# A change to a kernel

A Trainium2 kernel in Tile. Each change is traced through the code before it is run; then its result is given, and at the end why.

## The inputs

From the reference program:

~~~python
D_MODEL = 1024
BATCH = 1
SEQ = 1024
DEPTH = 2
PLE_DIM = 256
N_EVEN = (DEPTH + 1) // 2
N_ODD = DEPTH // 2
S5_WIDTH = D_MODEL // 2
S5_GROUP = 16
S5_GROUPS = S5_WIDTH // S5_GROUP
S5_STATE = 64
SB_HEAD_DIM = 64
SB_HEADS = (D_MODEL // 2) // SB_HEAD_DIM
SB_WIDTH = SB_HEADS * SB_HEAD_DIM
MIX_WIDTH = S5_WIDTH + SB_WIDTH
IN_WIDTH = S5_WIDTH + 3 * SB_WIDTH
Q_BLOCK = 128
POOL_WINDOWS = (2, 4, 8, 16)
POOL_GROUP = D_MODEL // len(POOL_WINDOWS)
D_FF = 4 * D_MODEL
EPS = 1e-6
DT_MIN = 1e-3
DT_MAX = 1e-1
kernel_name = "hybrid_s5_stickbreak_pool_trunk"
_first_inputs = setup_inputs
_narrow_inputs = setup_inputs
~~~

The reference program's inputs, by name, type and shape:

~~~text
x: float32 [1, 1024, 1024]
p: float32 [2, 1, 1024, 256]
ln_mix_even: float32 [1, 1024]
w_in_even: float32 [1, 1024, 2048]
s5_lambda_re: float32 [1, 32, 64]
s5_lambda_im: float32 [1, 32, 64]
s5_log_dt: float32 [1, 32]
s5_b_re: float32 [1, 32, 64, 16]
s5_b_im: float32 [1, 32, 64, 16]
s5_c_re: float32 [1, 32, 16, 64]
s5_c_im: float32 [1, 32, 16, 64]
s5_d: float32 [1, 512]
s5_w_glu: float32 [1, 512, 512]
sb_q_gain: float32 [1, 64]
sb_k_gain: float32 [1, 64]
w_out_even: float32 [1, 1024, 1024]
ln_mix_odd: float32 [1, 1024]
pool_w: float32 [1, 4, 256, 256]
pool_scale: float32 [1, 1024]
ln_mlp: float32 [2, 1024]
w_mlp_up: float32 [2, 1024, 4096]
w_mlp_down: float32 [2, 4096, 1024]
ln_ple: float32 [2, 1024]
w_ple_gate: float32 [2, 1024, 1024]
w_ple_up: float32 [2, 256, 1024]
~~~

## The kernel

This version passes the check below. Parts that the changes do not touch are left out, as marked.

~~~python
import itertools
import math
from contextlib import ExitStack
import numpy as np
import concourse.bass as bass
import concourse.tile as tile
from concourse import mybir
from concourse.masks import make_identity
F32 = mybir.dt.float32
F32R = mybir.dt.float32r
BF16 = mybir.dt.bfloat16
I32 = mybir.dt.int32
AF = mybir.ActivationFunctionType
ALU = mybir.AluOpType
PSUM = bass.MemoryType.PSUM
P = 128
SEQ = 1024
HT = 512
EPS = 1e-6
LN2_HI = 0.693359375
LN2_LO = -2.12194440e-4
PIO2_1 = 1.5703125
PIO2_2 = 4.837512969970703125e-4
PIO2_3 = 7.549789948768648e-8
MAGIC = 12582912.0
NEG = -1.0e30
CST, CST_N = {}, 0
# ... lines 28 to 30 left out
GAIN_N = 62
G_EVEN, G_ODD, G_POOL, G_MLP, G_PLE = 0, 8, 16, (24, 32), (40, 48)
class Kern:
    def __init__(self, ctx, tc, A):
        self.tc, self.nc, self.A = tc, tc.nc, A
        self.sb = ctx.enter_context(tc.tile_pool(name="sb", bufs=1))
        self.hi = ctx.enter_context(tc.tile_pool(name="hi", bufs=1))
        self.ps = ctx.enter_context(tc.tile_pool(name="ps", bufs=1, space=PSUM))
        self.bufs = dict(t2=3, acc=2, u=26, at=8, wq=4, r0=1, r1=1, wr=2, wh=8, mm=2, z=2, b=2, av=1, st=1)
        self.n = 0
    def t(self, shape, tag, dt=F32, name=None, bufs=None):
        self.n += 1
        if bufs is None:
            bufs = self.bufs.get(tag, 1)
        pool = self.sb if tag in ("u", "at", "wh") else self.hi
        return pool.tile(shape, dt, tag=tag, name=f"{name or tag}_{self.n}", bufs=bufs)
    def u(self, shape, name, dt=F32):
        return self.t(shape, "u", dt, name)
    def a(self, shape, name, dt=F32):
        return self.t(shape, "at", dt, name)
    def p(self, shape, tag, dt=F32):
        self.n += 1
        return self.ps.tile(shape, dt, tag=tag, name=f"{tag}_{self.n}", bufs=self.bufs[tag])
    def const(self, shape, name, dt=F32):
        return self.hi.tile(shape, dt, tag="c_" + name, name=name, bufs=1)
    def consts(self):
        nc, A, v = self.nc, self.A, self.nc.vector
# ... lines 58 to 76 left out
    def s5_block(self):
        self.blk = [[self.t([P, 1024], "wh", name="s5blk"), 0] for _ in range(4)]
    def s5t(self, shape, dt=F32):
        n = int(np.prod(shape[1:]))
        b = next(b for b in self.blk if b[1] + n <= 1024)
        ap = b[0][0:shape[0], b[1]:b[1] + n]
        b[1] += n
        if dt != F32:
            ap = ap.bitcast(dt)
        if len(shape) > 2:
            names = "abcd"[:len(shape) - 1]
            ap = ap.rearrange(f"p ({' '.join(names)}) -> p {' '.join(names)}", **dict(zip(names, shape[1:])))
        return ap
    def s5_small(self, name):
        if name not in self.small:
            self.small[name] = self.s5t([P, 16])
        return self.small[name]
# ... lines 94 to 113 left out
        k, r, r2, ps, pc, m, m1 = (self.s5_small(f"sc{i}") for i in range(7))
# ... lines 115 to 145 left out
    def s5_params(self):
        nc, A = self.nc, self.A
# ... lines 148 to 166 left out
        S = self.s5_small
# ... lines 168 to 178 left out
        AR, AI = AR2[:, :, 0, :], AI2[:, :, 0, :]
# ... lines 180 to 276 left out
        for lo in (0, 4):
# ... lines 278 to 285 left out
    def s5_pass(self, gt):
# ... lines 287 to 289 left out
        Y = self.Y[gt]
# ... lines 291 to 318 left out
        M = self.a([P, 8, P], "M")
# ... lines 320 to 325 left out
        VT = self.t([P, 8, P], "wq", name="VT")
# ... lines 327 to 341 left out
        U = self.a([P, 8, P], "U")
        for hb in range(2):
            pt = self.p([P, 4, P], "z")
            for i in range(4):
                nc.tensor.transpose(pt[:, i], uT[:, 4 * hb + i].rearrange("p r h -> p (r h)"), self.ident)
            nc.scalar.copy(out=U[:, 4 * hb:4 * hb + 4], in_=pt)
        yield
        co, si = tab[:, 0], tab[:, 1]
        V = []
        for ri in range(2):
            pv = self.p([P, 4, P], "z")
            for gl in range(8):
                m, g2 = gl // 2, gl % 2
                nc.tensor.matmul(pv[64 * g2:64 * g2 + 64, m], VT[:, 2 * m + ri, 64 * g2:64 * g2 + 64], U[:, gl],
                                 start=True, stop=True)
            V.append(pv)
        yield
        tt = lambda e, o, a, b, op: e.tensor_tensor(out=o, in0=a, in1=b, op=op)
        W, S = (self.t([P, 2, 4, P], "wq", name=nm) for nm in "WS")
        for ri in range(2):
# ... lines 362 to 365 left out
            for m in range(4):
                v.tensor_tensor_scan(out=S[:, ri, m], data0=self.mag8[:, 4 * gt + m:4 * gt + m + 1].to_broadcast([P, P]),
                                     data1=a[:, m], initial=0.0, op0=ALU.mult, op1=ALU.add)
            yield
        X = self.a([P, 2, 4, P], "X")
# ... lines 371 to 379 left out
        py = [self.p([P, 4, P], "z") for _ in range(2)]
# ... lines 381 to 390 left out
            nc.scalar.copy(out=yT[:, :, g2::2, :].rearrange("p t g h -> p g t h"),
                           in_=py[g2].rearrange("p g (t h) -> p g t h", h=16))
        yield
        for hb in range(2):
            pt = self.p([P, 4, P], "z")
            for i in range(4):
                nc.tensor.transpose(pt[:, i], yT[:, 4 * hb + i].rearrange("p g h -> p (g h)"), self.ident)
            self.last_y = nc.scalar.copy(out=Y[:, 4 * hb:4 * hb + 4, :], in_=pt)
        yield
    def split(self, src, hi, lo, hi_eng="a", lo_eng="v"):
        nc = self.nc
        if hi_eng == "a":
            nc.scalar.copy(out=hi, in_=src)
        else:
            nc.vector.tensor_copy(out=hi, in_=src)
        e = nc.vector if lo_eng == "v" else nc.gpsimd
        e.tensor_tensor(out=lo, in0=src, in1=hi.bitcast(F32), op=ALU.subtract)
    def act(self, K, name, tag="u"):
        out = []
        for k in range(0, K, 2):
            tg = tag if isinstance(tag, str) else tag[k // 2]
            hi, lo = (self.t([P, 2, HT], tg, F32R, name + e) for e in "hl")
            out += [(hi[:, i, :], lo[:, i, :]) for i in range(2)]
        return out
    def wload(self, src, K, tags=("wr", "wh"), hi_eng="a"):
        raw = self.t([P, 1024], tags[0], name="wr")
        hi, lo = (self.t([P, 1024], tags[1], F32R, name="w") for _ in range(2))
        self.nc.sync.dma_start(out=raw, in_=src)
        self.split(raw, hi, lo, hi_eng)
        return tuple(t.rearrange("p (k n) -> p k n", k=K) for t in (hi, lo))
    def gemm(self, ps, w, m, x, first=True, last=True, turn=0, going=False):
        K = len(x)
        cs = slice(m * P, (m + 1) * P)
        for n in range(K):
            k = (n + turn) % K
            (wh, wl), (xh, xl) = (w[0][:, k, cs], w[1][:, k, cs]), x[k]
            for i, (a, b) in enumerate(((wh, xh), (wl, xh), (wh, xl))):
                self.nc.tensor.matmul(ps, a, b, start=(first and n == 0 and i == 0),
                                      stop=(last and n == K - 1 and i == 2), skip_group_check=going)
    def gemm_wide(self, ps, w, x):
        for k in range(8):
            xh, xl = x[k]
            for i in range(3):
                for p, (wh, wl) in zip(ps, w):
                    a, b = ((wh, xh), (wl, xh), (wh, xl))[i]
                    self.nc.tensor.matmul(p, a[:, k], b, start=(k == 0 and i == 0), stop=(k == 7 and i == 2))
    def norm_add(self, hf, x, add_eng):
        nc = self.nc
        if self.acc[hf] is None:
            self.acc[hf] = self.t([P, HT], "acc")
            nc.scalar.activation(out=self.acc[hf], in_=x, func=AF.Square)
        else:
            sq = self.t([P, HT], "t2", name="sq")
            nc.scalar.activation(out=sq, in_=x, func=AF.Square)
            e = nc.vector if add_eng == "v" else nc.gpsimd
            e.tensor_tensor(out=self.acc[hf], in0=self.acc[hf], in1=sq, op=ALU.add)
    def rsqrt(self, ps, n, out):
        nc, v = self.nc, self.nc.vector
        a = self.t([P, HT], "t2", name="ra")
        nc.scalar.activation(out=a, in_=ps, func=AF.Ln, bias=self.eps, scale=1.0 / n)
        nc.scalar.activation(out=out, in_=a, func=AF.Exp, scale=-0.5)
        nc.scalar.activation(out=a, in_=out, func=AF.Square)
        v.scalar_tensor_tensor(out=a, in0=ps, scalar=n * EPS, in1=a, op0=ALU.add, op1=ALU.mult)
        v.tensor_scalar(out=a, in0=a, scalar1=-0.5 / n, scalar2=1.5, op0=ALU.mult, op1=ALU.add)
        v.tensor_tensor(out=out, in0=out, in1=a, op=ALU.mult)
    def norm_end(self, hf):
        ps = self.p([P, HT], "st")
        self.nc.tensor.matmul(ps, self.ones, self.acc[hf], start=True, stop=True)
        self.r[hf] = self.t([P, HT], f"r{hf}")
        self.rsqrt(ps, 1024.0, self.r[hf])
    def order(self, ins, after):
        if after is not None:
            self.tc.add_manual_dep(ins.ins, after.ins.name, mybir.DependencyInfo(
                mybir.DependencyClass.NoSync, mybir.DependencyReason.DATA), reason="order")
    def gained(self, x, gcol, hi, lo):
        g = self.gain[:, gcol:gcol + 1]
        self.nc.scalar.activation(out=hi, in_=x, func=AF.Copy, scale=g)
        self.nc.vector.scalar_tensor_tensor(out=lo, in0=x, scalar=g, in1=hi.bitcast(F32), op0=ALU.mult, op1=ALU.subtract)
    def plain(self, hf, k, x, out):
        if self.open[hf] % 8 == 0:
            self.acc[hf] = None
        self.open[hf] += 1
        g = self.gain[:, G_PLE[1] + k:G_PLE[1] + k + 1]
        self.nc.scalar.activation(out=out, in_=x, func=AF.Copy, scale=g)
        self.norm_add(hf, x, "v")
    def final(self, hf, k, x, gcol, add_eng="v", tag="u"):
        if self.open[hf] % 8 == 0:
            self.acc[hf], self.xg[hf] = None, self.act(8, "xg", tag)
        self.open[hf] += 1
        self.gained(x, gcol + k, *self.xg[hf][k])
        self.norm_add(hf, x, add_eng)
    def load_x(self, hf, after=None):
        x = []
        for k in range(0, 8, 2):
            t = self.u([P, 2, HT], "x")
            self.order(self.nc.sync.dma_start(out=t, in_=self.A["x"][hf][:, k:k + 2, :]), after)
            x += [t[:, 0, :], t[:, 1, :]]
        return x
    def proj_u(self):
        nc = self.nc
        self.gain = self.const([P, GAIN_N], "gain")
        nc.sync.dma_start(out=self.gain[:, 0:60], in_=self.A["gain"])
        x = [[self.u([P, 2, HT], "x") for _ in range(4)] for hf in range(2)]
        load = lambda hf, k: nc.sync.dma_start(out=x[hf][k], in_=self.A["x"][hf][:, 2 * k:2 * k + 2, :])
        w = [[self.t([P, 1024], tag, dt) for tag, dt in (("wr", F32), ("at", F32R), ("at", F32R))] for _ in range(2)]
        def wpart(i, b):
            raw, hi, lo = (t[:, b * HT:(b + 1) * HT] for t in w[i])
            nc.sync.dma_start(out=raw, in_=self.A["w_in"][i][:, b * HT:(b + 1) * HT])
            self.split(raw, hi, lo)
        for k in range(4):
            if k == 0:
# ... lines 502 to 506 left out
                continue
            load(0, k)
            for i in range(2):
                self.final(0, 2 * k + i, x[0][k][:, i, :], G_EVEN, "g")
        w = [tuple(t.rearrange("p (k n) -> p k n", k=8) for t in hl[1:]) for hl in w]
        for j in (2, 3):
            w.append(self.wload(self.A["w_in"][j], 8, ("wr", ("at", "wq")[j - 2])))
        self.consts()
        for k in range(4):
            load(1, k)
        ps = [self.p([P, HT], tag) for tag in "zzbb"]
        self.gemm_wide(ps[0:2], w[0:2], self.xg[0])
        self.norm_end(0)
        self.gemm_wide(ps[2:4], w[2:4], self.xg[0])
        for k in range(8):
            self.final(1, k, x[1][k // 2][:, k % 2, :], G_EVEN, "v")
        for j in range(4):
            self.put_u(0, j, ps[j])
        for j in range(4):
            ps = self.p([P, HT], "mm")
            self.gemm(ps, w[j], 0, self.xg[1])
            if j == 0:
                self.norm_end(1)
            self.put_u(1, j, ps)
            yield
    def proj(self, hf, m0, put, ws):
        for j in range(4):
            ps = self.p([P, HT], "mm")
            self.gemm(ps, next(ws), 0, self.xg[hf])
            put(hf, j, ps)
            yield
    def ahead(self, n, loads):
        ready = [load() for load in loads[:n]]
        for i in range(len(loads)):
            yield ready.pop(0)
            if i + n < len(loads):
                ready.append(loads[i + n]())
    def put_u(self, hf, j, ps):
        sp = lambda x: x.rearrange("p (c t) -> p c t", t=8)
        self.nc.vector.tensor_tensor(out=self.Y[j][:, :, 64 * hf:64 * hf + 64].rearrange("p t c -> p c t"),
                                     in0=sp(ps), in1=sp(self.r[hf]), op=ALU.mult)
    def qk_dst(self, which, hf, j):
        return (self.k if which else self.q)[hf][j // 2][:, j % 2, :]
    def put_qk(self, which, hf, j, ps):
        nc, v = self.nc, self.nc.vector
        if j == 0:
            self.sqs = []
# ... lines 554 to 556 left out
        nc.scalar.activation(out=sq, in_=d, func=AF.Square)
        self.sqs.append(sq)
        if j == 3:
            self.st = self.p([P, HT], "st")
            for i, sq in enumerate(self.sqs):
                nc.tensor.matmul(self.st[32 * i:32 * i + 32], self.sel, sq, start=True, stop=True)
        if j == 3:
# ... lines 564 to 566 left out
            nc.scalar.copy(out=hi, in_=r)
            v.scalar_tensor_tensor(out=r4, in0=hi.bitcast(F32), scalar=self.gain[:, 59:60], in1=r, op0=ALU.mult, op1=ALU.subtract)
            for i in range(4):
                pb = self.p([P, HT], "b")
# ... lines 571 to 573 left out
    def put_v(self, hf, j, ps):
        nc = self.nc
        t = self.t([P, HT], "t2", name="vT")
        nc.vector.tensor_tensor(out=t, in0=ps, in1=self.r[hf], op=ALU.mult)
        pt = self.p([P, 4, P], "b")
        for i in range(4):
            nc.tensor.transpose(pt[:, i], t[:, i * P:(i + 1) * P], self.ident)
        nc.scalar.copy(out=self.v[2 * hf + j // 2][:, :, j % 2 * P:j % 2 * P + P], in_=pt)
    def attention(self):
        nc, v = self.nc, self.nc.vector
        self.av = [[], []]
        units = [(hf, pair, i, hs) for hf in range(2) for pair in range(4) for i in range(4)
                 for hs in (((0, 1),), ((0,), (1,)))[hf]]
        state = {}
        banks = itertools.cycle("z"), itertools.cycle(("z", "z", "st"))
        def scores(new):
            hf, pair, i, _ = new[0]
            N = (4 * hf + i + 1) * P
            heads = []
            for unit in new:
                W = len(unit[3]) * N
# ... lines 595 to 613 left out
        def softplus(unit):
            zs, na, rz, N = state[unit]
            nc.scalar.activation(out=na, in_=na, func=AF.Exp)
            nc.scalar.activation(out=na, in_=na, func=AF.Ln, bias=1.0)
            for n in range(len(unit[3])):
                rev = slice((n + 1) * N - 1, n * N - 1 if n else None, -1)
                v.tensor_tensor_scan(out=rz[:, rev], data0=na[:, rev], data1=rz[:, rev], initial=0.0, op0=ALU.add, op1=ALU.add)
        def weights(unit):
            zs, na, rz, N = state[unit]
            v.tensor_tensor(out=zs, in0=zs, in1=rz, op=ALU.subtract)
            nc.scalar.activation(out=zs, in_=zs, func=AF.Exp)
        def turned(unit):
            zs, wT, _, N = state[unit]
            n_all = len(unit[3]) * N // P
            for k0 in range(0, n_all, 4):
                k1 = min(n_all, k0 + 4)
                pt = self.p([P, HT], "b")
                for kb in range(k0, k1):
                    nc.tensor.transpose(pt[:, (kb - k0) * P:(kb - k0 + 1) * P], zs[:, kb * P:(kb + 1) * P], self.ident)
                nc.scalar.copy(out=wT[:, k0 * P:k1 * P], in_=pt[:, 0:(k1 - k0) * P])
        def values(done):
            hf, pair, i, _ = done[0]
            nk = 4 * hf + i + 1
# ... lines 637 to 641 left out
            for kb in range(nk):
                for o in range(2):
                    cs = slice(pair % 2 * P + o * 64, pair % 2 * P + o * 64 + 64)
                    w, at = (wT[0], o * nk + kb) if len(wT) == 1 else (wT[o], kb)
                    nc.tensor.matmul(self.avp[64 * o:64 * o + 64, i * P:(i + 1) * P], self.v[kb // 4 * 2 + pair // 2][:, kb % 4, cs],
                                     w[:, at * P:(at + 1) * P], start=(kb == 0), stop=(kb == nk - 1))
            if i == 3:
                self.split(self.avp, *self.av[hf][pair])
        for n in range(len(units) + 4):
            back = lambda lag: units[n - lag] if 0 <= n - lag < len(units) else (None, None, None, None)
            if back(4)[0] == 0:
                values([back(4)])
# ... lines 654 to 668 left out
    def glu(self):
# ... lines 670 to 675 left out
        yield
        w = [self.wload(self.A["w_glu"][i], 4) for i in range(2)]
        sp = lambda x: x.rearrange("p (t c) -> p t c", t=8)
        e = [self.u([P, 8, P], "e") for _ in range(4)]
        for hf in range(2):
# ... lines 681 to 684 left out
            for m in range(4):
                ps = self.p([P, HT], "mm")
                self.gemm(ps, w[m // 2], m % 2, Yp)
                nc.scalar.activation(out=e[m][:, :, cs], in_=sp(ps), func=AF.Exp, scale=-1.0)
                if hf == 1:
                    nc.scalar.activation(out=e[m], in_=e[m], func=AF.Ln, bias=1.0)
                    nc.scalar.activation(out=e[m], in_=e[m], func=AF.Exp, scale=-1.0)
                    nc.vector.tensor_tensor(out=self.Y[m], in0=self.Y[m], in1=e[m], op=ALU.mult)
                yield
    def out_s5(self, hf, h, last=False):
        mix = self.act(4, "mix")
        for m in range(4):
            nat = lambda x: x.rearrange("p (c t) -> p t c", t=8)
            self.split(self.Y[m][:, :, 64 * hf:64 * hf + 64], *(nat(x) for x in mix[m]))
        yield from self.w_out(0, hf, mix, h, last)
    def w_out(self, part, hf, mix, h, last=False, tag="wh"):
        for n in range(8):
            if n % 2 == 0:
                w = self.wload(self.A["w_out"][4 * part + n // 2], 4, ("wr", tag))
            ps = self.p([P, HT], "mm")
            self.gemm(ps, w, n % 2, mix)
            self.nc.vector.tensor_tensor(out=h[n], in0=h[n], in1=ps, op=ALU.add)
            if last:
                self.final(hf, n, h[n], G_MLP[0], "v")
            yield
    def mlp(self, i, f, halves, h, tag="at"):
        nc, v = self.nc, self.nc.vector
        load = lambda m: self.wload(self.A["w_up"][i, 4 * f + m], 8)
        n_up = 2 if tag == "wh" else 4
        up = [load(m) for m in range(n_up)]
        hid = {}
        for hf in halves:
            x = self.xg[hf]
            hid[hf] = self.act(4, "hid", tag)
            for m in range(4):
                ps = self.p([P, HT], "mm")
                self.gemm(ps, up[m], 0, x)
                if self.r[hf] is None:
                    self.norm_end(hf)
                hi, lo = hid[hf][m]
                t = self.t([P, HT], "t2", name="relu")
                v.scalar_tensor_tensor(out=t, in0=ps, scalar=0.0, in1=self.r[hf], op0=ALU.max, op1=ALU.mult)
                nc.scalar.activation(out=hi, in_=t, func=AF.Square)
                nc.scalar.activation(out=t, in_=t, func=AF.Square)
                v.tensor_tensor(out=lo, in0=t, in1=hi.bitcast(F32), op=ALU.subtract)
                if m + n_up < 4:
                    up.append(load(m + n_up))
                yield
        dn = None
        for hf in halves:
            for m in range(8):
                ps = self.p([P, HT], "mm")
                if m % 2 == 0:
                    dn = self.wload(self.A["w_down"][i, 4 * f + m // 2], 4)
                self.gemm(ps, dn, m % 2, hid[hf])
                v.tensor_tensor(out=h[hf][m], in0=h[hf][m], in1=ps, op=ALU.add)
                yield
    def order7(self, i, f, nm, h, xq):
        A, H = self.A, {}
        up, down = {}, {}
        for a in range(2):
            for b in range(2):
                if nm == 2:
                    up[a, b] = [A["w_up"][i, 4 * f + 2 * a + b]]
                    down[a, b] = [A["w_down"][i, 4 * f + 2 * b + a]]
                else:
                    up[a, b] = [A["w_up"][i, 4 * f + 4 * a + 2 * b + j] for j in range(2)]
                    down[a, b] = [A["w_down"][i, 4 * f + 4 * b + 2 * j + a] for j in range(2)]
        H = {}
        U = dict(order=(1, 2, 5, 6, 7, 3, 4), src=up, K=4, T=nm, prep=self.prep_x, X=xq, put=self.put_up, H=H, nm=nm)
        D = dict(order=(1, 5, 6, 7, 3, 4, 2), src=down, K=nm, T=4, prep=self.prep_h, H=H, put=self.put_down, h=h, nm=nm)
        return [U, D]
    TAGS7 = {(0, 0): "wq", (0, 1): "u", (1, 0): "wq", (1, 1): "wr"}
    def load7(self, ph, *quads):
        q = ph.setdefault("q", {})
        for ab in quads:
            q[ab] = []
            for src in ph["src"][ab]:
                t = self.t([P, 1024], self.TAGS7[ab], name="q7")
                self.nc.sync.dma_start(out=t, in_=src)
                q[ab].append(t)
    def wsplit7(self, raws):
        out = []
        for x in raws:
            hi, lo = (self.t([P, 1024], "wh", F32R, name="w") for _ in range(2))
            self.split(x, hi, lo)
            out.append((hi, lo))
        return out
    def comb(self, o, a, b, op, eng="v"):
        (self.nc.vector if eng == "v" else self.nc.gpsimd).tensor_tensor(out=o, in0=a, in1=b, op=op)
    def prep_w(self, ph, n):
        q = ph["q"]
        q11, q12, q21, q22 = q[0, 0], q[0, 1], q[1, 0], q[1, 1]
        to, a, b, op = {5: (q21, q21, q22, ALU.add), 6: (q11, q21, q11, ALU.add), 7: (q21, q11, q22, ALU.subtract),
                        3: (q11, q11, q12, ALU.add)}.get(n, ((), (), (), None))
        for z in zip(to, a, b):
            self.comb(*z, op)
        return self.wsplit7({1: q11, 2: q12, 5: q21, 6: q11, 7: q21, 3: q11, 4: q22}[n])
# ... lines 783 to 795 left out
    def pair7(self, nm):
        return tuple(self.t([P, 2, HT], "at", F32R, nm + e) for e in "hl")
    def less(self, o, a, b):
        self.nc.vector.scalar_tensor_tensor(out=o, in0=a, scalar=-1.0, in1=b, op0=ALU.mult, op1=ALU.subtract)
    def prep_x(self, ph, n):
        x11, x21, x22, t2 = ph["X"]
# ... lines 802 to 814 left out
    def prep_x_gate(self, ph, n):
        x11, x21, x22, t2 = ph["X"]
        out = []
        for j in range(2):
            hi, lo = self.pair7("xs")
            if n in (1, 6, 2, 3):
                self.split({1: x11, 6: t2, 2: x21, 3: x22}[n][j], hi, lo)
            else:
                a, b = {5: (x22, t2), 7: (t2, x11), 4: (t2, x21)}[n]
                for e in range(2):
                    t = self.t([P, HT], "t2", name="xt")
                    self.comb(t, a[j][:, e, :], b[j][:, e, :], ALU.subtract)
                    self.split(t, hi[:, e, :], lo[:, e, :])
            out += [(hi[:, e, :], lo[:, e, :]) for e in range(2)]
        return out
    def prep_h(self, ph, n):
        H = ph["H"]
        h11, h12, h21, h22 = (H.get(ab) for ab in ((0, 0), (0, 1), (1, 0), (1, 1)))
        src = {1: h11, 5: h11, 6: h11, 2: h21, 7: h12, 3: h22, 4: h11}[n]
        out = []
        for j in range(ph["nm"] // 2):
            if n in (5, 7):
                a, b = {5: (h11, h12), 7: (h22, h12)}[n]
                self.comb(src[j], a[j], b[j], ALU.subtract)
            elif n in (6, 4):
                self.less(h11[j], h11[j], {6: h22, 4: h21}[n][j])
# ... lines 841 to 844 left out
    def put_up(self, ph, n, t, ps):
        nc, v = self.nc, self.nc.vector
        H = ph["H"]
        add = lambda x: v.tensor_tensor(out=x, in0=x, in1=ps, op=ALU.add)
        def tile(a, b):
            if t == 0 and (a, b) not in H:
                H[a, b] = [self.u([P, 2, HT], "H") for _ in range(ph["nm"] // 2)]
            return H[a, b][t // 2][:, t % 2, :]
        def end(x, src, sign):
            nc.scalar.activation(out=x, in_=src, func=AF.Relu, scale=sign)
            nc.scalar.activation(out=x, in_=x, func=AF.Square)
        if n == 1:
            nc.scalar.copy(out=tile(0, 0), in_=ps)
        elif n == 5:
            nc.scalar.copy(out=tile(1, 1), in_=ps)
        elif n == 6:
            nc.scalar.copy(out=tile(0, 1), in_=ps)
        elif n == 4:
            end(tile(1, 0), ps, -1.0)
        else:
            a, b, sign = {2: (0, 0, 1.0), 7: (1, 1, -1.0), 3: (0, 1, 1.0)}[n]
            x = tile(a, b)
            add(x)
            end(x, x, sign)
    def gate(self, ph, n, part, x, bank):
        nc, v = self.nc, self.nc.vector
        H = ph["H"]
        done = {6: (0, 1), 1: (0, 0), 7: (1, 1), 4: (1, 0)}.get(n)
        pu = {}
        def fetch():
            a, hf = done[0], 1 - done[1]
            for src, key, make in ((self.A["w_pu"][1, a], ("w", a), self.u), (self.A["p"][1, hf], ("p", hf), self.a)):
                if self.held.get(key[0], (None,))[0] != key:
                    raw = self.t([P, 1024], "wq", name="pl")
                    nc.sync.dma_start(out=raw, in_=src)
                    hi, lo = (make([P, 1024], "pl", F32R) for _ in range(2))
                    self.split(raw, hi, lo)
                    self.held[key[0]] = key, (hi, lo)
        def embed():
            w, e = (tuple(y.rearrange("p (k n) -> p k n", k=2) for y in self.held[key][1]) for key in "wp")
            for t in range(4):
                pu[t] = bank()
                self.gemm(pu[t], w, t, [tuple(y[:, k, :] for y in e) for k in range(2)])
        def tile(a, b, t):
            if (a, b) not in H:
                H[a, b] = [self.u([P, 2, HT], "H") for _ in range(2)]
            return H[a, b][t // 2][:, t % 2, :]
        def put(t, ps):
# ... lines 893 to 900 left out
            elif n == 6:
                to((1, 1), (1, 1))
                self.comb(tile(0, 1, t), tile(0, 1, t), tile(1, 1, t), ALU.add)
                to((1, 0), (1, 0))
            elif n == 7:
                to((1, 0), (1, 0))
                to((1, 1), (1, 1))
            if done:
                m, hf = 4 * done[0] + t, 1 - done[1]
                y, hk = tile(*done, t), ph["h"][hf][m]
                for cs in (slice(0, HT),) if (n, t) != (4, 3) else (slice(0, 256), slice(256, HT)):
                    tt = lambda o, a, b, op: v.tensor_tensor(out=o[:, cs], in0=a[:, cs], in1=b[:, cs], op=op)
                    if n == 4:
                        tt(y, y, ps, ALU.subtract)
                    tt(y, y, self.r[hf], ALU.mult)
                    nc.scalar.activation(out=y[:, cs], in_=y[:, cs], func=AF.Sigmoid)
                    tt(y, y, pu[t], ALU.mult)
                    if n == 4 and t < 3:
                        self.comb(hk, hk, y, ALU.add)
                    else:
                        tt(hk, hk, y, ALU.add)
                    nc.sync.dma_start(out=self.A["out"][m, :, hf * HT + cs.start:hf * HT + cs.stop], in_=hk[:, cs])
        if done:
            fetch()
        if n == 4:
            embed()
            for t in range(4):
                ps = bank()
                for k in range(4):
                    self.gemm(ps, part(k), t, [x[k]], k == 0, k == 3)
                put(t, ps)
            return
        ps = [bank() for _ in range(4)]
        for k in range(4):
            for t in range(4):
                self.gemm(ps[t], part(k), t, [x[k]], k == 0, k == 3)
        if n == 1:
            self.preload()
            for hf in (0, 1):
                self.norm_end(hf)
        if done:
            embed()
        for t in range(4):
            put(t, ps[t])
    def put_down(self, ph, n, t, ps):
        hA, hB = ph["h"]
        x, op = {1: (hB[t], ALU.add), 2: (hB[t], ALU.add), 5: (hA[4 + t], ALU.subtract), 6: (hA[t], ALU.add),
                 7: (hA[4 + t], ALU.subtract), 3: (hA[t], ALU.add), 4: (hB[4 + t], ALU.subtract)}[n]
        self.nc.vector.tensor_tensor(out=x, in0=x, in1=ps, op=op)
    BANKS7 = ("z", "z", "b", "b"), ("mm", "mm", "av", "st")
    FREE7 = {"up": {7: ((0, 0),), 3: ((1, 0), (0, 1)), 4: ((1, 1),)}, "down": {7: ((0, 0),), 3: ((1, 0),), 4: ((1, 1),), 2: ((0, 1),)}}
    def seven(self, phases, after=lambda ph, n: None):
        jobs = [(p, n) for p in range(len(phases)) for n in phases[p]["order"]]
        turn = itertools.count()
        chain = {}
        def prep(p, n):
            ph = phases[p]
            x = ph["prep"](ph, n)
            w = ph.get("prep_w", self.prep_w)(ph, n)
            if "gate" not in ph and p + 1 < len(phases):
                self.load7(phases[p + 1], *self.FREE7["up" if ph["order"][1] == 2 else "down"].get(n, ()))
            return w, x
        def banks(p, n, T):
            which = {1: 0, 6: 0, 7: 0, 4: 0, 5: 1, 3: 1, 2: 2}[n]
            if n in (1, 5, 2):
                tags = self.BANKS7[(p + min(which, 1)) % 2]
                chain[which] = [self.p([P, HT], tag) for tag in (tags[2:] if T == 2 and n == 2 else tags[:T])]
            return chain[which]
        ready = prep(*jobs[0])
        for at, (p, n) in enumerate(jobs):
            (w, x), ph = ready, phases[p]
            if at + 1 < len(jobs):
                ready = prep(*jobs[at + 1])
            kk = ph["K"] // len(w)
            views = [tuple(y.rearrange("p (k n) -> p k n", k=kk) for y in hl) for hl in w]
            part = lambda k: tuple(y[:, k % kk:k % kk + 1, :] for y in views[k // kk])
            if "gate" in ph:
                tags = sum(self.BANKS7, ())
                ph["gate"](ph, n, part, x, lambda: self.p([P, HT], tags[next(turn) % 8]))
            else:
                for t, ps in enumerate(banks(p, n, ph["T"])):
                    for k in range(ph["K"]):
                        self.gemm(ps, part(k), t, [x[k]], k == 0 and n in (1, 5, 2), k == ph["K"] - 1, going=True)
                    ph["put"](ph, n, t, ps)
            after(p, n)
            yield
    def mlp_rest(self, i, h, xq):
        hA, hB = h
        phases = self.phases
        for f, nm in ((1, 2), (4, 4), (6, 4)):
            phases += self.order7(i, f, nm, h, xq)
        def after(p, n):
            if p != mark:
# ... lines 994 to 1006 left out
        def last(n):
            if n not in (7, 3, 4, 2):
                return
            hf, k0, which = {7: (0, 4, 2), 3: (0, 0, 3), 4: (1, 4, 1), 2: (1, 0, 0)}[n]
            gx[which] = [self.u([P, 2, HT], "X") for _ in range(2)]
            for t in range(4):
                self.plain(hf, k0 + t, h[hf][k0 + t], gx[which][t // 2][:, t % 2, :])
            if n == 2:
                for a, b, c in zip(gx[3], gx[2], gx[0]):
                    self.comb(a, b, a, ALU.subtract)
                    self.comb(a, a, c, ALU.add)
        gx = [None] * 4
        mark = len(phases) - 1
        if i == 1:
            phases.append(dict(src={(a, b): [self.A["w_gate"][1, 4 * a + 2 * b + j] for j in range(2)]
                                    for a in range(2) for b in range(2)},
                               order=(3, 2, 1, 5, 6, 7, 4), K=4, T=4, prep=self.prep_x_gate, prep_w=self.prep_w_gate, X=gx, gate=self.gate, H={},
                               nm=4, h=h))
        yield from self.seven(phases, after)
    def raws(self, hf):
        x = []
        for k in range(0, 8, 2):
            t = self.u([P, 2, HT], "X")
            for e in range(2):
                hi, lo = self.xg[hf][k + e]
                self.comb(t[:, e, :], hi.bitcast(F32), lo.bitcast(F32), ALU.add)
            self.comb(t, t, self.r[hf].unsqueeze(1).to_broadcast([P, 2, HT]), ALU.mult)
            x.append(t)
        return x[:2], x[2:]
    def mlp_all(self, i, h):
        solo = self.mlp(i, 0, (1,), h)
        xq = []
        self.phases = self.order7(i, 2, 4, h, xq)
        self.load7(self.phases[0], (0, 0), (1, 0))
        x12, x22 = self.raws(0)
        self.load7(self.phases[0], (0, 1))
        run(steps(solo, 4))
        x11, x21 = self.raws(1)
        for a, b, c in zip(x12, x22, x11):
            self.comb(a, a, b, ALU.subtract)
            self.comb(a, a, c, ALU.subtract)
        xq += [x11, x21, x22, x12]
        run(steps(solo, 4))
        run(solo)
        self.load7(self.phases[0], (1, 1))
        run(self.mlp_rest(i, h, xq))
    def ple_load(self, i):
        load = lambda tag, src: (self.t([P, 1024], tag, name="pl"), src)
        self.early = [load("wq", self.A["p"][i, 0]), load("wq", self.A["w_pu"][i, 0]), load("wq", self.A["w_gate"][i, 0]),
                      load("wq", self.A["p"][i, 1])]
        for t, src in self.early:
            self.nc.sync.dma_start(out=t, in_=src)
    def ple_split(self):
        out = []
        for (raw, _), tag in zip(self.early, ("at", "wh", "wh", "at")):
            hi, lo = (self.t([P, 1024], tag, F32R, name="pl") for _ in range(2))
            self.split(raw, hi, lo)
            out.append((hi, lo))
        for hf in range(2):
            self.pt[hf] = [tuple(x[:, k * HT:(k + 1) * HT] for x in out[3 * hf]) for k in range(2)]
        v = lambda hl, K: tuple(t.rearrange("p (k n) -> p k n", k=K) for t in hl)
        self.early = v(out[1], 2), v(out[2], 8)
    def ple(self, i, halves, h):
        nc, v = self.nc, self.nc.vector
        A = self.A
        jobs = [(m, hf) for m in range(8) for hf in halves]
        early, self.early = self.early or (None, None), None
        wu = {0: early[0] or self.wload(A["w_pu"][i, 0], 2)}
        w = {0: early[1] or self.wload(A["w_gate"][i, 0], 8)}
        ups, depth, x = [], 4, list(self.xg)
        def up(at):
            if at < len(jobs):
                m, hf = jobs[at]
                if m // 4 not in wu:
                    wu[1] = self.wload(A["w_pu"][i, 1], 2)
                ups.append(self.p([P, HT], "zb"[at // 2 % 2]))
                self.gemm(ups[at], wu[m // 4], m % 4, self.pt[hf])
        for at in range(depth):
            up(at)
        for at, (m, hf) in enumerate(jobs):
            if m + 1 not in w and m < 7:
                w[m + 1] = self.wload(A["w_gate"][i, m + 1], 8)
            hk = h[hf][m]
            ps = self.p([P, HT], "mm")
            self.gemm(ps, w[m], 0, x[hf], turn=4)
            if self.r[hf] is None:
                self.preload()
                self.norm_end(hf)
            sg = self.t([P, HT], "t2", name="sg")
            v.tensor_tensor(out=sg, in0=ps, in1=self.r[hf], op=ALU.mult)
            self.last_act = nc.scalar.activation(out=sg, in_=sg, func=AF.Sigmoid)
            v.tensor_tensor(out=sg, in0=sg, in1=ups[at], op=ALU.mult)
            v.tensor_tensor(out=hk, in0=hk, in1=sg, op=ALU.add)
            up(at + depth)
            if i == 1:
                nc.sync.dma_start(out=A["out"][m, :, hf * HT:(hf + 1) * HT], in_=hk)
            else:
                self.final(hf, m, hk, G_ODD, "v", ("at", "at", "u", "u"))
            yield
        for hf in halves:
            self.r[hf] = None
    def pool(self, hf, h):
        nc, v, g = self.nc, self.nc.vector, self.nc.gpsimd
        xg = self.xg[hf]
        self.preload()
        add = lambda e, o, a, b: e.tensor_tensor(out=o, in0=a, in1=b, op=ALU.add)
        win = {}
        def start(m):
            gi = m // 2
            ps = self.p([P, HT], "av")
            if m % 4 == 0:
                self.pw = self.wload(self.A["pool_w"][m // 4], 4)
            wt = [t[:, 2 * (gi % 2):2 * (gi % 2) + 2] for t in self.pw]
            self.gemm(ps, wt, m % 2, xg[2 * gi:2 * gi + 2])
            if m == 0:
                self.norm_end(hf)
            z, nx = (self.t([P, 16 + HT], "wq", name=nm) for nm in ("pz", "win"))
            if hf == 0:
                g.memset(z[:, 0:16], 0.0)
            else:
                nc.scalar.copy(out=z[:, 0:16], in_=self.halo[:, m, :])
            v.scalar_tensor_tensor(out=z[:, 16:], in0=ps, scalar=self.gain[:, G_POOL + m:G_POOL + m + 1], in1=self.r[hf],
                                   op0=ALU.mult, op1=ALU.mult)
            if gi == 0:
                add(v, nx[:, 16:], z[:, 16:], z[:, 15:15 + HT])
            else:
                w = 2 << gi
                first = 0.0
                if hf == 1:
                    first = self.tail[:, m:m + 1]
                v.tensor_tensor_scan(out=nx[:, 16:], data0=z[:, 16:], data1=z[:, 16 - w:16 + HT - w], initial=first,
                                     op0=ALU.add, op1=ALU.subtract)
            if hf == 0:
                nc.scalar.copy(out=self.halo[:, m, :], in_=z[:, HT:])
                if gi:
                    nc.scalar.copy(out=self.tail[:, m:m + 1], in_=nx[:, 15 + HT:])
            v.tensor_tensor(out=h[m], in0=h[m], in1=z[:, 16:], op=ALU.subtract)
            win[m] = nx, z
        def finish(m):
            gi = m // 2
            cur, _ = win.pop(m)
            if hf == 0:
                v.tensor_tensor(out=cur[:, 16:32], in0=cur[:, 16:32], in1=self.corr[:, gi, :], op=ALU.mult)
            v.scalar_tensor_tensor(out=h[m], in0=cur[:, 16:], scalar=0.5 / (1 << gi), in1=h[m], op0=ALU.mult, op1=ALU.add)
            self.final(hf, m, h[m], G_MLP[1])
        start(0)
        for m in range(8):
            if m < 7:
                start(m + 1)
            finish(m)
            yield
        self.r[hf] = None
    def preload(self):
        load = lambda: self.nc.scalar.preload_act_table_set("natural_log_exp_and_others")
        if self.last_act is None:
            return load()
        with self.tc.issue_after(self.last_act.ins):
            load()
    def build(self):
        nc, v = self.nc, self.nc.vector
        self.acc, self.av, self.pair_end, self.last_act = {}, {}, {}, None
        self.open, self.held = [0, 0], {}
        self.xg, self.r, self.pt = [None, None], [None, None], [None, None]
        self.preload()
        self.Y = [self.u([P, 8, P], "Y") for _ in range(4)]
        s5 = chain(self.s5_params(), *(self.s5_pass(gt) for gt in range(4)))
        self.k, self.q, self.v = [[], []], [[], []], []
        ws = self.ahead(2, [lambda c=c: self.wload(self.A["w_in"][c], 8) for _ in range(2)
                            for c in (8, 9, 10, 11, 12, 13, 14, 15, 4, 5, 6, 7)])
        def kvq(hf):
            self.k[hf] = [self.u([P, 2, HT], "k") for _ in range(2)]
            yield from self.proj(hf, 8, lambda *a: self.put_qk(1, *a), ws)
            self.v += [self.u([P, 4, 2 * P], "v") for _ in range(2)]
            yield from self.proj(hf, 12, self.put_v, ws)
            self.q[hf] = [self.u([P, 2, HT], "q") for _ in range(2)]
            yield from self.proj(hf, 4, lambda *a: self.put_qk(0, *a), ws)
        att = self.attention()
        h = [None, None]
        kv = chain(self.proj_u(), kvq(0), kvq(1))
        weave(steps(kv, 20), s5, 2.6)
        run(s5)
        weave(kv, att, 4.05)
        self.r = [None, None]
        weave(self.glu(), att, 3.08)
        h[0] = self.load_x(0)
        run(steps(att, 3))
        weave(self.w_out(1, 0, self.av[0], h[0]), att, 2.6)
        h[1] = self.load_x(1)
        weave(self.out_s5(1, h[1]), att, 2.6)
        weave(self.out_s5(0, h[0], True), att, 2.6)
        solo = self.mlp(0, 0, (0,), h, "wh")
        weave(steps(solo, 4), att, 5.1)
        weave(steps(solo, 5), att, 2.6)
        run(att)
        run(self.w_out(1, 1, self.av[1], h[1], True, "wq"))
        run(solo)
        self.mlp_all(0, h)
        self.halo = self.ident.rearrange("p (m t) -> p m t", t=16)
        self.tail = self.identb.bitcast(F32)[:, 0:8]
        self.corr = self.maskb.bitcast(F32).rearrange("p (g t) -> p g t", t=16)
        nc.sync.dma_start(out=self.maskb.bitcast(F32), in_=self.A["corr"])
        run(self.ple(0, (0,), h))
        ple_b = self.ple(0, (1,), h)
        run(steps(ple_b, 1))
        pool = self.pool(0, h[0])
        weave(ple_b, pool, 1.5)
        run(pool)
        solo = self.mlp(1, 0, (0,), h, "at")
        run(steps(solo, 1))
        pool = self.pool(1, h[1])
        weave(solo, pool, 0.71)
        run(pool)
        self.mlp_all(1, h)
def chain(*gens):
    for gen in gens:
        yield from gen
def steps(gen, n):
    for _ in range(n):
        yield next(gen)
def run(gen):
    for _ in gen:
        pass
def weaving(main, bg, rate):
    due = 0.0
    for at in main:
        due += rate
        while due >= 1.0:
            next(bg, None)
            due -= 1.0
        yield at
def weave(main, bg, rate):
    run(weaving(main, bg, rate))
def _layout(inp):
    f = {k: np.asarray(a) for k, a in inp.items()}
    c = np.ascontiguousarray
    col = lambda a: a.reshape(-1, P).T
    A = {}
    def cols(w, n):
        k = w.shape[0] // P
        return c(w.reshape(k, P, -1, n).transpose(2, 1, 0, 3).reshape(-1, P, k * n))
# ... lines 1247 to 1251 left out
    blocks = lambda w, k, n: w.reshape(-1, k, P, w.shape[1] // n, n).transpose(3, 0, 2, 1, 4).reshape(-1, P, k * n)
    A["w_up"] = np.stack([np.concatenate([blocks(w[:, :512], 8, 128), blocks(w[:, 512:1024], 4, 256), blocks(w[:, 1024:], 2, 512)])
                          for w in f["w_mlp_up"]])
    A["w_down"] = np.stack([np.concatenate([cols(w[:512], 256)] + [cols(b, 512) for b in w[512:].reshape(14, 256, 1024)])
# ... lines 1256 to 1266 left out
    two = lambda a: np.concatenate([a, a])[:, None]
    A["gain"] = c(np.concatenate(
        [col(f["ln_mix_even"][0]), col(f["ln_mix_odd"][0]), col(f["pool_scale"][0]), col(f["ln_mlp"][0]), col(f["ln_mlp"][1]),
         col(f["ln_ple"][0]), col(f["ln_ple"][1]), two(f["sb_q_gain"][0]), two(f["sb_k_gain"][0]), np.full((P, 1), EPS, np.float32),
# ... lines 1271 to 1290 left out
def kernel(**inputs):
# ... lines 1292 to 1294 left out
    arrays, A = {}, {}
    for name, a in _layout(inputs).items():
        arrays["in_" + name] = a
        A[name] = nc.dram_tensor("in_" + name, a.shape, mybir.dt.from_np(a.dtype), kind="ExternalInput").ap()
    A["out"] = nc.dram_tensor("out_h", (8, P, SEQ), F32, kind="ExternalOutput").ap()
# ... lines 1300 to 1306 left out
~~~

## The check

Each version is built for the chip and then run in the instruction-level simulator with its race detector on. The run must end, and the outputs must be finite and agree with the reference within bounds. A version can fail by a data race, a semaphore race, a deadlock, NaN or inf, wrong values, a read of memory that it has not written, or a refusal by the build. The simulator fills memory that was never written with NaN and refuses most reads of bytes that still belong to an earlier tile. Tile gives a tile its slot at its first write; tiles of one tag take their slots in the order in which the code first writes them, while other ready work may be reordered; a deadlock over slots is found when the kernel is built.

## Change 1, to the kernel above

~~~diff
--- before.py
+++ after.py
@@ -406,10 +406,11 @@
         e = nc.vector if lo_eng == "v" else nc.gpsimd
         e.tensor_tensor(out=lo, in0=src, in1=hi.bitcast(F32), op=ALU.subtract)
     def act(self, K, name, tag="u"):
-        out = []
+        out, self.whole = [], []
         for k in range(0, K, 2):
             tg = tag if isinstance(tag, str) else tag[k // 2]
             hi, lo = (self.t([P, 2, HT], tg, F32R, name + e) for e in "hl")
+            self.whole.append((hi.bitcast(F32), lo.bitcast(F32)))
             out += [(hi[:, i, :], lo[:, i, :]) for i in range(2)]
         return out
     def wload(self, src, K, tags=("wr", "wh"), hi_eng="a"):
@@ -476,6 +477,7 @@
     def final(self, hf, k, x, gcol, add_eng="v", tag="u"):
         if self.open[hf] % 8 == 0:
             self.acc[hf], self.xg[hf] = None, self.act(8, "xg", tag)
+            self.xw[hf] = self.whole
         self.open[hf] += 1
         self.gained(x, gcol + k, *self.xg[hf][k])
         self.norm_add(hf, x, add_eng)
@@ -523,7 +525,7 @@
         for j in range(4):
             self.put_u(0, j, ps[j])
         for j in range(4):
-            ps = self.p([P, HT], "mm")
+            ps = self.p([P, HT], ("mm", "mm", "av", "z")[j])
             self.gemm(ps, w[j], 0, self.xg[1])
             if j == 0:
                 self.norm_end(1)
@@ -707,11 +709,11 @@
             if last:
                 self.final(hf, n, h[n], G_MLP[0], "v")
             yield
-    def mlp(self, i, f, halves, h, tag="at"):
+    def mlp(self, i, f, halves, h, tag="at", up=()):
         nc, v = self.nc, self.nc.vector
         load = lambda m: self.wload(self.A["w_up"][i, 4 * f + m], 8)
         n_up = 2 if tag == "wh" else 4
-        up = [load(m) for m in range(n_up)]
+        up = list(up) + [load(m) for m in range(len(up), n_up)]
         hid = {}
         for hf in halves:
             x = self.xg[hf]
@@ -869,9 +871,10 @@
     def gate(self, ph, n, part, x, bank):
         nc, v = self.nc, self.nc.vector
         H = ph["H"]
-        done = {6: (0, 1), 1: (0, 0), 7: (1, 1), 4: (1, 0)}.get(n)
+        quarters = {6: (0, 1), 1: (0, 0), 7: (1, 1), 4: (1, 0)}
+        done = quarters.get(n)
         pu = {}
-        def fetch():
+        def fetch(done):
             a, hf = done[0], 1 - done[1]
             for src, key, make in ((self.A["w_pu"][1, a], ("w", a), self.u), (self.A["p"][1, hf], ("p", hf), self.a)):
                 if self.held.get(key[0], (None,))[0] != key:
@@ -920,8 +923,8 @@
                     else:
                         tt(hk, hk, y, ALU.add)
                     nc.sync.dma_start(out=self.A["out"][m, :, hf * HT + cs.start:hf * HT + cs.stop], in_=hk[:, cs])
-        if done:
-            fetch()
+        if done or n == 2:
+            fetch(done or quarters[1])
         if n == 4:
             embed()
             for t in range(4):
@@ -1023,25 +1026,38 @@
                                order=(3, 2, 1, 5, 6, 7, 4), K=4, T=4, prep=self.prep_x_gate, prep_w=self.prep_w_gate, X=gx, gate=self.gate, H={},
                                nm=4, h=h))
         yield from self.seven(phases, after)
-    def raws(self, hf):
+    def joined(self, hf):
         x = []
-        for k in range(0, 8, 2):
+        for hi, lo in self.xw[hf]:
             t = self.u([P, 2, HT], "X")
-            for e in range(2):
-                hi, lo = self.xg[hf][k + e]
-                self.comb(t[:, e, :], hi.bitcast(F32), lo.bitcast(F32), ALU.add)
+            self.comb(t, hi, lo, ALU.add)
             self.comb(t, t, self.r[hf].unsqueeze(1).to_broadcast([P, 2, HT]), ALU.mult)
             x.append(t)
         return x[:2], x[2:]
-    def mlp_all(self, i, h):
-        solo = self.mlp(i, 0, (1,), h)
-        xq = []
-        self.phases = self.order7(i, 2, 4, h, xq)
+    def normed(self, hf, h, gcol):
+        x = [self.u([P, 2, HT], "X") for _ in range(4)]
+        for k in range(8):
+            self.nc.vector.scalar_tensor_tensor(out=x[k // 2][:, k % 2, :], in0=h[k], scalar=self.gain[:, gcol + k:gcol + k + 1],
+                                                in1=self.r[hf], op0=ALU.mult, op1=ALU.mult)
+        return x[:2], x[2:]
+    def first_up(self, i):
+        return [self.wload(self.A["w_up"][i, m], 8) for m in range(2)]
+    def between(self, i, solo):
+        run(steps(solo, 1))
+        self.norm_end(1)
+        run(steps(solo, 1))
+        up = self.first_up(i)
+        run(solo)
+        return up
+    def mlp_all(self, i, h, up):
+        solo = self.mlp(i, 0, (1,), h, up=up)
+        self.phases = self.order7(i, 2, 4, h, xq := [])
         self.load7(self.phases[0], (0, 0), (1, 0))
-        x12, x22 = self.raws(0)
+        run(steps(solo, 2))
+        x12, x22 = self.joined(0)
         self.load7(self.phases[0], (0, 1))
-        run(steps(solo, 4))
-        x11, x21 = self.raws(1)
+        run(steps(solo, 2))
+        x11, x21 = self.normed(1, h[1], G_MLP[i])
         for a, b, c in zip(x12, x22, x11):
             self.comb(a, a, b, ALU.subtract)
             self.comb(a, a, c, ALU.subtract)
@@ -1166,7 +1182,7 @@
         nc, v = self.nc, self.nc.vector
         self.acc, self.av, self.pair_end, self.last_act = {}, {}, {}, None
         self.open, self.held = [0, 0], {}
-        self.xg, self.r, self.pt = [None, None], [None, None], [None, None]
+        self.xg, self.xw, self.r, self.pt = ([None, None] for _ in range(4))
         self.preload()
         self.Y = [self.u([P, 8, P], "Y") for _ in range(4)]
         s5 = chain(self.s5_params(), *(self.s5_pass(gt) for gt in range(4)))
@@ -1199,8 +1215,7 @@
         weave(steps(solo, 5), att, 2.6)
         run(att)
         run(self.w_out(1, 1, self.av[1], h[1], True, "wq"))
-        run(solo)
-        self.mlp_all(0, h)
+        self.mlp_all(0, h, self.between(0, solo))
         self.halo = self.ident.rearrange("p (m t) -> p m t", t=16)
         self.tail = self.identb.bitcast(F32)[:, 0:8]
         self.corr = self.maskb.bitcast(F32).rearrange("p (g t) -> p g t", t=16)
@@ -1214,9 +1229,9 @@
         solo = self.mlp(1, 0, (0,), h, "at")
         run(steps(solo, 1))
         pool = self.pool(1, h[1])
-        weave(solo, pool, 0.71)
+        weave(steps(solo, 7), pool, 1.2)
         run(pool)
-        self.mlp_all(1, h)
+        self.mlp_all(1, h, self.between(1, solo))
 def chain(*gens):
     for gen in gens:
         yield from gen
~~~

### Trace

1. The diff, hunk by hunk.
- `act` also records whole-tile views in `self.whole`; `final` keeps them in `self.xw[hf]`.
- `proj_u`: the last four outputs take PSUM tags mm, mm, av, z instead of four times mm.
- `mlp` takes ready weights `up`, and loads only the missing ones (tags wr, wh).
- `gate`: `fetch` takes a quarter and also runs at n == 2 (tags wq, u, at).
- `raws` becomes `joined` (half 0) and `normed` (half 1, from `h`); both write four u tiles.
- `between` and `first_up` are new; `mlp_all` interleaves solo steps differently.
- `build`: `xw` is created, `between` is called twice, and the pool weave runs 7 steps at rate 1.2.

2. `act`/`final`. Does `self.whole` still belong to xg when it is saved? `self.act(8, "xg", tag)` runs and `self.xw[hf] = self.whole` follows immediately, so no "hid" or "mix" call intervenes. `joined(0)` then reads four pairs of [P,2,HT] views. For i=0 the last opening of half 0 is `out_s5(0, h[0], True)`; for i=1 it is `pool(0)`, which replaces the views set by `ple`. The pairs match `self.xg[0]`, and the sum is the former sum over both e.

3. `proj_u` banks. The tags hold mm 2, z 2, b 2, av 1, st 1: eight banks, unchanged. j=2 takes av and j=3 takes z. The earlier two z tiles are read by `put_u(0, 0..1)`, emitted before. By j=3 the S5 generator has advanced 2+3+2=7 times, partly in unprinted lines. Could j=3 sit in a cycle with S5's z tiles? The j=3 tile needs only `w[3]`, `xg[1]`, and `put_u(1,3)` with `r[1]`, set at j=0. At most it waits for older z tiles, whose readers need no j=3 result before their release: `Y[3]` is read only by a later `s5_pass`. No circle arises on the printed lines.

4. `between(0, solo)`. solo yields 4 up + 8 down = 12; 4+5=9 are done. One step gives down m=5, then `norm_end(1)`, one step gives m=6 (loads dn), then `first_up`, then m=7. `acc[1]` is complete, because `w_out(1,1,…,True)` called `final` eight times. `r[1]` was None since `self.r = [None, None]`, and the st bank is free of attention after `run(att)`.

5. wh slots at that point (8). Live: hid 4 (solo's tag is "wh") and dn 2, so 2 remain, while `first_up` needs 4. The second pair must wait for hid or dn, whose last reader is the m=7 gemm, coded later. Is this a deadlock? The m=7 gemm needs an mm bank, hid and dn, all already written, and its add needs `h[0][7]`; none needs the new weights. Ready work may go ahead, so the slots free and the pair follows.

6. `between(1, solo)`. 1+7=8 steps are done; then m=4, `norm_end(1)`, m=5, `first_up` (4 wh), m=6 (dn 2), m=7. hid is in at. Live wh: dn 2 + 4 + 2 = 8 at most, pool's weights being released by `start(7)`. The weave gives 7×1.2=8.4, so 8 `next` calls; pool has 8 yields, and `run(pool)` then executes `self.r[hf] = None`. That precedes `norm_end(1)`, so the new r is not wiped. A smaller count from rounding would be made up by `run(pool)`.

7. pool against the solo's wh: `mlp` loads 4 weights = 8 slots at its first step; pool's `pw` needs 2, freed by the m=0 gemm already emitted. Later dn loads and the second `pw` each follow gemms coded earlier. u: h 8, xg[0] 8, old xg[1] 4 leave 6 slots, three new pairs; the fourth pair begins at `finish(6)`, after `start(6)` and the releases of old pairs. Fits.

8. `mlp_all`. `up` holds m=0,1; `range(len(up), n_up)` adds m=2,3 from `w_up[i, m]` (f=0), giving the same blocks. wh is 8 in all. `self.r[1]` is set, so the norm inside is skipped. `xq := []` is a legal positional argument, and `xq` is filled before `mlp_rest`.

9. `joined(0)` u slots: 8 + 8 + 8 = 24 live, 2 free. Tile 1 takes the 25th; its add is the last read of xg pair 0, freeing two. `load7` (0,1) takes 2, making 8+8+4+2=22; `normed` adds 4 for 26 exactly, even before xg[1] is freed.

10. `normed(1, h[1], G_MLP[i])`. Does `h[1]` still hold the value the norm saw? Four solo steps have run, all up projections; the down adds into `h[1]` begin at step five and are emitted afterwards, and Tile orders write after read. The gain is 24 or 32, the column `final` used in `w_out` or `pool`. Product h·gain·r equals (hi+lo)·r up to rounding. Operands are SBUF fp32 [P,HT] with a [P,1] scalar, which the Trainium skill's VectorE page permits.

11. `gate` at n=2: `fetch(quarters[1])` gives a=0, hf=1. At n=1 both keys equal `self.held`, so nothing reloads, and `embed` finds the tiles. at order is now xs3, xs2, xs1 (4 each), p 2, xs5. p takes slots freed by the n=2 gemm; xs5 uses the other two and two from the n=1 gemm, which needs only banks freed by the n=3 puts. No circle there.

12. Same hunk, wq and u. `load7` holds four wq and two u for the gate weights; `prep_w_gate` is left out, so the release point is unseen. Suppose the raw "pl" waits for prep_w(5) or (6): these need wh slots from gemms n=2 and n=1, which need neither the n=2 put nor xs5. A release only at prep_w(7) would have needed gemm n=5, which waits on banks freed by the n=1 put, whose new H tiles follow the pl pair in tag u; that circle would exist before the change as well. H tiles at n=2 now follow the pl pair in tag u.

13. Weighing. No unordered access, unwritten read or illegal operand appeared. The riskiest new accesses are the early `fetch` and the second `first_up` pair. The latter is closed by the m=7 gemm needing nothing from it; the former by gemms n=2 and n=1 being independent of p. What remains is a slot deadlock through unprinted lines. The forecast is a pass.

Verdict before the run: it passes the check (chance of passing: 83 in 100).

### Result

The version passed the check. It also gave the right result on a Trainium2 chip.

## Why change 1 passed

A near version deadlocked:

~~~text
DeadlockException: Deadlock detected!
Tile w_918_5303 (needed by I-5306, InstTensorCopy from kernel.py::403) is waiting for a slot of tag 'wh' of pool 'sb' (bufs=8); all of that tag's slots are held by hidh_784_4553, hidh_786_4555, hidl_785_4554, hidl_787_4556, w_911_5290, w_912_5291, w_914_5296, w_915_5297.
Tile wr_928_5349 (needed by I-5352, InstDMACopy from kernel.py::419) is waiting for a slot of tag 'wr' of pool 'hi' (bufs=2); all of that tag's slots are held by wr_917_5302, wr_925_5343.
[cut]
~~~

From that version to this one:

~~~diff
--- before.py
+++ after.py
@@ -1030,7 +1030,8 @@
         x = []
         for hi, lo in self.xw[hf]:
-            self.comb(lo, hi, lo, ALU.add)
-            self.comb(lo, lo, self.r[hf].unsqueeze(1).to_broadcast([P, 2, HT]), ALU.mult)
-            x.append(lo)
+            t = self.u([P, 2, HT], "X")
+            self.comb(t, hi, lo, ALU.add)
+            self.comb(t, t, self.r[hf].unsqueeze(1).to_broadcast([P, 2, HT]), ALU.mult)
+            x.append(t)
         return x[:2], x[2:]
     def normed(self, hf, h, gcol):
@@ -1045,4 +1046,5 @@
         run(steps(solo, 1))
         self.norm_end(1)
+        run(steps(solo, 1))
         up = self.first_up(i)
         run(solo)
~~~

The weakest place is the new `first_up(i)` inside `between`, at i=0, where solo's `hid` uses tag `wh` (8 slots). The added second `run(steps(solo, 1))` protects it. It runs down step m=6, so that step's `dn` pair is written first. hid 4 + dn 2 + the first new pair 2 = 8. The second pair waits for slots that the m=7 gemm releases. That gemm loads nothing, since m=7 is odd, and needs no new weight.

The near version lacked that line, so `first_up` came after m=5 and `norm_end(1)`, before m=6's `dn` load. The message matches: tag `wh` is held by four `hid` tiles and `w_911`, `w_912`, `w_914`, `w_915`, which are most likely the two new pairs. `w_918` waits; by the name counter it is most likely m=6's `dn`. The `hid` tiles are freed only by gemms that need that `dn`. The new pairs are freed only by the up gemms of `mlp_all`, whose `mm` tiles come after those of m=6 and m=7 in a tag of two slots. That closes the circle. The waiting `wr_928` follows from it.

The deciding rule is stated with the check: tiles of one tag are first written in code order, while other ready work may be reordered. The other difference, the in-place `lo` in `joined`, was not run apart. The message names no `u` tile, but it is cut.

The trace in hindsight. Step 5 decided it, and its count of 4 + 2 live with 2 left holds; the near run's `wh` message confirms the four `hid` slots in it. One aside is false. Step 3 says "`Y[3]` is read only by a later `s5_pass`"; `glu` (`in0=self.Y[m]`) and `out_s5` (`self.split(self.Y[m]...`) read it too. Both run later, so the step's end stands. The recounts in steps 6 (7 × 1.2 gives 8 `next` calls), 7 and 9 (22, then 26) agree with the code. Steps 3 and 12 leaned on left-out S5, `put` and `prep_w_gate` lines; the pass settles those doubts about z, `wq` and `u` for this version.

To carry over. When weight loads are hoisted ahead of remaining steps of a generator that shares their slot tag, count the live slots and, where these, the hoisted tiles and those the remaining steps still write do not all fit, check that every tile of that tag the releasing gemm still needs is written before the hoisted ones.
